# A change to a kernel

A Trainium2 kernel in Tile for eight cores. Each change is traced through the code before it is run; then its result is given, and at the end why.

## The inputs

From the reference program:

~~~python
D_MODEL = 2048
BATCH = 1
SEQ = 256
DEPTH = 1
POOL_WINDOWS = (2, 4, 8, 16)
POOL_GROUPS = 4
POOL_WIDTH = D_MODEL // 2
POOL_GROUP_DIM = POOL_WIDTH // POOL_GROUPS
GLA_HEADS = 4
GLA_KEY_DIM = D_MODEL // 2
GLA_VALUE_DIM = D_MODEL
GLA_HEAD_K = GLA_KEY_DIM // GLA_HEADS
GLA_HEAD_V = GLA_VALUE_DIM // GLA_HEADS
GLA_GATE_RANK = 16
GLA_GATE_TAU = 16.0
GLA_CHUNK = 64
D_FF = -(-8 * D_MODEL // (3 * 256)) * 256
N_BRANCHES = 2
EPS = 1e-6
IN_SIZES = (POOL_WIDTH, GLA_KEY_DIM, GLA_KEY_DIM, GLA_VALUE_DIM, GLA_GATE_RANK, GLA_VALUE_DIM, N_BRANCHES * D_MODEL)
D_IN = sum(IN_SIZES)
kernel_name = "hybrid_pool_gla_gated_block"
_drawn_inputs = setup_float32
def setup_float32(seed: int = 0) -> dict:
    key = jax.random.key(0)
    ks = jax.random.split(key, 20)
    f32 = jnp.float32
    L = DEPTH
    def nrm(k, shape, fan_in):
        return jax.random.normal(k, shape, f32) * (fan_in ** -0.5)
    def gain(k, shape):
        return 1.0 + 0.05 * jax.random.normal(k, shape, f32)
    return {
        "x": jax.random.normal(ks[0], (BATCH, SEQ, D_MODEL), f32),
        "norm_mix_pre": gain(ks[1], (L, D_MODEL)),
        "w_in": nrm(ks[2], (L, D_MODEL, D_IN), D_MODEL),
        "w_gate_up": nrm(ks[3], (L, GLA_GATE_RANK, GLA_KEY_DIM), GLA_GATE_RANK),
        "b_gate": 0.1 * jax.random.normal(ks[4], (L, GLA_KEY_DIM), f32),
        "w_pool": nrm(ks[5], (L, POOL_GROUPS, POOL_GROUP_DIM, POOL_GROUP_DIM), POOL_GROUP_DIM),
        "pool_scale": gain(ks[6], (L, POOL_WIDTH)),
        "gla_norm": gain(ks[7], (L, GLA_HEAD_V)),
        "w_branch_a": nrm(ks[8], (L, POOL_WIDTH, D_MODEL), POOL_WIDTH),
        "w_branch_b": nrm(ks[9], (L, GLA_VALUE_DIM, D_MODEL), GLA_VALUE_DIM),
        "b_branch_gates": 0.01 * jax.random.normal(ks[10], (L, N_BRANCHES, D_MODEL), f32),
        "w_out": nrm(ks[11], (L, D_MODEL, D_MODEL), D_MODEL),
        "norm_mix_post": gain(ks[12], (L, D_MODEL)),
        "norm_ffn_pre": gain(ks[13], (L, D_MODEL)),
        "w_ffn_gate": nrm(ks[14], (L, D_MODEL, D_FF), D_MODEL),
        "w_ffn_up": nrm(ks[15], (L, D_MODEL, D_FF), D_MODEL),
        "w_ffn_down": nrm(ks[16], (L, D_FF, D_MODEL), D_FF),
        "norm_ffn_post": gain(ks[17], (L, D_MODEL)),
    }
def setup_float32(seed=0):
    import zlib
    import numpy as np
    out = dict(_drawn_inputs(seed))
    spreads = {}
    factors = {'b_gate': 2.943, 'b_branch_gates': 8.0}
    for name, (base, spread) in spreads.items():
        noise = np.random.default_rng([zlib.crc32(name.encode()), seed]).standard_normal(out[name].shape)
        drawn = base * np.exp(spread * noise) if base else spread * noise
        out[name] = __import__('jax').numpy.asarray(drawn.astype(out[name].dtype))
    for name, factor in factors.items():
        out[name] = (out[name] * factor).astype(out[name].dtype)
    return out
def setup_inputs():
    return {k: jnp.asarray(v).astype(jnp.bfloat16) for k, v in setup_float32(0).items()}
~~~

## The kernel

This version passes the check below.

~~~python
import numpy as np
import concourse.bass as bass
from concourse import mybir
C8 = ("core_a", "core_b", "hbm")
F32 = mybir.dt.float32
BF = mybir.dt.bfloat16
I32 = mybir.dt.int32
U8 = mybir.dt.uint8
A = mybir.AluOpType
ACT = mybir.ActivationFunctionType
GROUPS = [list(range(8))]
EPS = 1e-6
D = 2048
P = 128
WINS = (2, 4, 8, 16)
SIZES = (64, 32, 16, 8, 4, 2, 1)
def input_shard_spec():
    return {
        "w_gate_up": (None, None, C8),
        "b_gate": (None, C8),
        "w_pool": (None, ("core_a", "core_b"), None, "hbm"),
        "pool_scale": (None, C8),
        "gla_norm": (None, "hbm"),
        "w_branch_a": (None, None, C8),
        "w_branch_b": (None, None, C8),
        "b_branch_gates": (None, None, C8),
        "w_out": (None, C8, None),
        "w_ffn_gate": (None, None, C8),
        "w_ffn_up": (None, None, C8),
        "w_ffn_down": (None, C8, None),
    }
def _consts():
    import ml_dtypes
    bf = ml_dtypes.bfloat16
    t = np.arange(P)
    cm = np.zeros((P, 9, P), np.float32)
    mk = np.zeros((P, 8, P), np.uint8)
    for l, s in enumerate(SIZES):
        for i in range(P):
            r = (i // (2 * s)) * 2 * s + s - 1
            if i > r:
                cm[r + 1 : i + 1, l, i] = 1
                mk[r - s + 1 : r + 1, l, i] = 1
            else:
                cm[i + 1 : r + 1, l, i] = 1
    cm[:, 7, :] = t[:, None] > t[None, :]
    cm[:, 8, :] = t[:, None] <= t[None, :]
    mk[:, 7, :] = np.eye(P)
    cm /= 16.0
    pool = np.zeros((8, P, 384), np.float32)
    for c in range(8):
        w = WINS[c // 2]
        full = np.zeros((256, 256), np.float32)
        for i in range(256):
            lo = max(i + 1 - w, 0)
            full[lo : i + 1, i] = 1.0 / (i + 1 - lo)
            full[i, i] -= 1.0
        pool[c, :, :256] = full[:128]
        pool[c, :, 256:] = full[128:, 128:]
    b8 = (t[:, None] // 8 == t[None, :] // 8).astype(np.float32)
    ident = np.eye(P, dtype=np.float32)
    return (
        cm.reshape(P, 9 * P).astype(bf),
        mk.reshape(P, 8 * P),
        pool.reshape(8 * P, 384).astype(bf),
        b8,
        ident,
        ident.astype(bf),
    )
def kernel(tc, ins, outs):
    nc = tc.nc
    cm_np, mk_np, pool_np, b8_np, idf_np, idb_np = _consts()
    cm_d = nc.inline_tensor(cm_np, "c_levels")
    mk_d = nc.inline_tensor(mk_np, "c_masks")
    pl_d = nc.inline_tensor(pool_np, "c_pool")
    b8_d = nc.inline_tensor(b8_np, "c_grp")
    idf_d = nc.inline_tensor(idf_np, "c_idf")
    idb_d = nc.inline_tensor(idb_np, "c_idb")
    x = ins["x"][0]
    w_in = ins["w_in"][0]
    out = outs[0][0]
    from contextlib import ExitStack
    with ExitStack() as st:
        sb = st.enter_context(tc.sbuf_pool(name="sb", bufs=1))
        ps = st.enter_context(tc.psum_pool(name="ps", bufs=8))
        st.enter_context(tc.manual_schedule(engines={mybir.EngineType.PE}))
        def bank(dt=F32):
            return ps.tile([P, 512 if dt == F32 else 1024], dt, tag="b", name="bank")
        cnt = [0]
        def sbt(shape, dt=BF, name=None, **kw):
            cnt[0] += 1
            size = int(np.prod(shape[1:])) * (4 if dt in (F32, I32) else 2)
            if name is None and size >= 256:
                kw = {"tag": f"r{size}", "bufs": 5}
            return sb.tile(shape, dt, name=name or f"t{cnt[0]}", **kw)
        def after(inst, *others, sync=True):
            kind = mybir.DependencyClass.Sync if sync else mybir.DependencyClass.NoSync
            for o in others:
                tc.add_manual_dep(
                    inst.ins, o.ins.name,
                    mybir.DependencyInfo(kind, mybir.DependencyReason.DATA), reason="order",
                )
        table = [None]
        since = []
        def use_table(name):
            i = nc.scalar.preload_act_table_set(name)
            after(i, *since, sync=False)
            since.clear()
            table[0] = i
        def act(*args, **kw):
            i = nc.scalar.activation(*args, **kw)
            after(i, table[0], sync=False)
            since.append(i)
            return i
        def rsqrt(dst, ssq, inv_n, n):
            t = sbt([P, n], F32)
            act(t[:], ssq, ACT.Ln, scale=inv_n, bias=epst[:])
            return act(dst, t[:], ACT.Exp, scale=-0.5)
        def newton(dst, ssq, inv_n, n):
            v = sbt([P, n], F32)
            y = sbt([P, n], F32)
            t = sbt([P, n], F32)
            nc.vector.tensor_scalar(v[:], ssq, inv_n, EPS, A.mult, A.add)
            nc.vector.tensor_scalar(
                t[:].bitcast(I32), v[:].bitcast(I32), 1, -1, A.logical_shift_right, A.bitwise_xor
            )
            nc.vector.tensor_tensor(y[:].bitcast(I32), t[:].bitcast(I32), magic[:, 0:n], A.add)
            for it in range(3):
                nc.vector.tensor_tensor(t[:], y[:], y[:], A.mult)
                nc.vector.tensor_tensor(t[:], t[:], v[:], A.mult)
                nc.vector.tensor_scalar(t[:], t[:], -0.5, 1.5, A.mult, A.add)
                nc.vector.tensor_tensor(dst if it == 2 else y[:], y[:], t[:], A.mult)
        def exchange(dst, src, pattern, mode, sizes=None, stream=None):
            with tc.collective(
                replica_groups=GROUPS, shared_outs=[dst], sems=1, stream=stream
            ) as cc:
                (recv,) = cc.sems
                inc = cc.remote_dma_broadcast_einops(
                    dst, src, remote_sem=recv, sizes=sizes, **{mode: pattern}
                )
                cc.wait_inc(recv, inc, acquire=[dst])
            return cc.last_trigger
        queue = []
        def ld(out_, in_, dep=None, depth=4):
            d = nc.sync.dma_start(out=out_, in_=in_, allow_slow_non_contiguous=True)
            if len(queue) >= depth:
                after(d, queue[-depth])
            if dep is not None:
                after(d, dep)
            queue.append(d)
            return d
        pid = nc.sync.partition_id()
        pidv = nc.vector.partition_id()
        gprow = sbt([16, P], BF, "gprow")
        nc.scalar.dma_start(out=gprow[:], in_=ins["norm_mix_pre"][0].rearrange("(a p) -> a p", p=P))
        idb = sbt([P, P], BF, "idb")
        nc.scalar.dma_start(out=idb[:], in_=idb_d[:, :])
        x_sb = [sbt([P, D], BF, f"x{h}", tag="xs", bufs=2) for h in range(2)]
        def load_x(h):
            for u, eng in ((0, nc.scalar), (1, nc.sync)):
                cs = slice(u * 1024, u * 1024 + 1024)
                eng.dma_start(out=x_sb[h][:, cs], in_=x[h * P : (h + 1) * P, cs])
        load_x(0)
        glr_own = sbt([P, 2, 16], BF, "glr_own")
        nc.sync.dma_start(
            out=glr_own[:],
            in_=w_in[bass.ds(pid * 256, 256), 5120:5136].rearrange("(a p) c -> p a c", p=P),
        )
        idf = sbt([P, P], F32, "idf")
        nc.scalar.dma_start(out=idf[:], in_=idf_d[:, :])
        wgu = sbt([33, P], BF, "wgu")
        nc.gpsimd.memset(wgu[:], 0.0)
        nc.scalar.dma_start(out=wgu[0:16, :], in_=ins["w_gate_up"][0])
        nc.scalar.dma_start(out=wgu[32:33, :], in_=ins["b_gate"][:, :])
        def wcol(base, n, tile_, step=4, dep=None):
            for a in range(0, 16, step):
                ld(
                    tile_[:, a : a + step, :],
                    w_in[a * P : (a + step) * P, bass.ds(base + pid * n, n)].rearrange(
                        "(a p) c -> p a c", p=P
                    ),
                    dep,
                )
        wq = sbt([P, 16, P], BF, "wq", tag="wq")
        wcol(1024, P, wq, 8)
        wk = sbt([P, 16, P], BF, "wk", tag="wk")
        wcol(2048, P, wk, 8)
        load_x(1)
        cm = sbt([P, 9, P], BF, "cm")
        ld(cm[:].rearrange("p a b -> p (a b)"), cm_d[:, :])
        wp = sbt([P, 16, P], BF, "wp")
        wcol(0, P, wp, 8)
        plm = sbt([P, 384], BF, "plm")
        ld(plm[:], pl_d[bass.ds(pid * P, P), :])
        mk = sbt([P, 8, P], U8, "mk")
        ld(mk[:].rearrange("p a b -> p (a b)"), mk_d[:, :])
        wv = sbt([P, 16, 256], BF, "wv", tag="wv")
        wcol(3072, 256, wv)
        gnorm = sbt([P, 2], BF, "gnorm")
        ld(gnorm[:], ins["gla_norm"][0].rearrange("(a p) -> p a", p=P))
        pscale = sbt([P, 1], BF, "pscale")
        ld(pscale[:], ins["pool_scale"][0].rearrange("(p o) -> p o", o=1))
        wpool = sbt([P, 2, P], BF, "wpool")
        ld(wpool[:], ins["w_pool"][0, 0].rearrange("(a p) c -> p a c", p=P))
        wr = sbt([P, 16, 256], BF, "wr", tag="wr")
        wcol(5136, 256, wr)
        bgate = sbt([P, 2, 256], BF, "bgate")
        ld(bgate[:], ins["b_branch_gates"][0:1].broadcast_to([P, 2, 256]))
        wg = [sbt([P, 16, 256], BF, f"wg{n}", tag=f"wg{n}") for n in range(2)]
        wcol(7184, 256, wg[0])
        wcol(9232, 256, wg[1])
        wa = sbt([P, 8, 256], BF, "wa", tag="wq")
        wb = sbt([P, 16, 256], BF, "wb")
        wo = sbt([P, 2, D], BF, "wo", tag="wr")
        x_own = sbt([P, 2, 256], BF, "x_own")
        b8 = sbt([P, P], F32, "b8")
        gains = {nm: sbt([P, 256], BF, nm) for nm in ("norm_mix_post", "norm_ffn_pre", "norm_ffn_post")}
        wgu_f = [
            [sbt([P, 16, 256 if jp < 2 else 192], BF, f"w{nm}{jp}") for nm in ("gate", "up")]
            for jp in range(3)
        ]
        wd2 = [sbt([P, 2, D], BF, f"wd{n}", tag=t) for n, t in enumerate(("wv", "wg0", "wg1"))]
        wd = [wd2[j // 2][:, j % 2] for j in range(6)]
        def load_wa(dep=None):
            src = ins["w_branch_a"][0].rearrange("(a p) c -> p a c", p=P)
            for a in range(0, 8, 4):
                ld(wa[:, a : a + 4], src[:, a : a + 4], dep)
        def load_wb(dep=None):
            src = ins["w_branch_b"][0].rearrange("(a p) c -> p a c", p=P)
            for a in range(0, 16, 4):
                ld(wb[:, a : a + 4], src[:, a : a + 4], dep)
        def load_wo(dep=None):
            src = ins["w_out"][0].rearrange("(a p) c -> p a c", p=P)
            for k in range(2):
                for c in range(2):
                    cs = slice(c * 1024, c * 1024 + 1024)
                    ld(wo[:, k, cs], src[:, k, cs], dep)
            ld(b8[:], b8_d[:, :])
            for h in range(2):
                ld(
                    x_own[:, h, :],
                    x[bass.ds(pid * 16 + h * P, 16), :].rearrange("p (f n) -> (p f) n", f=8),
                )
            for nm, g in gains.items():
                ld(g[:], ins[nm][0:1].rearrange("o (f n) -> o f n", f=8).broadcast_to([16, 8, 256]))
        wsrc = [ins[nm][0].rearrange("(a p) c -> p a c", p=P) for nm in ("w_ffn_gate", "w_ffn_up")]
        wd_v = ins["w_ffn_down"][0]
        def load_gu(jp, dep=None):
            lo, n = jp * 256, (256 if jp < 2 else 192)
            for i in range(2):
                for a in range(0, 16, 4):
                    ld(wgu_f[jp][i][:, a : a + 4, :], wsrc[i][:, a : a + 4, lo : lo + n], dep)
        def load_down(dep=None):
            for a in range(5):
                for c in range(2):
                    cs = slice(c * 1024, c * 1024 + 1024)
                    ld(wd[a][:, cs], wd_v[a * P : (a + 1) * P, cs], dep)
            ld(wd[5][0:64, :], wd_v[640:704, :], dep)
        load_wa()
        load_wb()
        epst = sbt([P, 1], F32, "epst")
        nc.vector.memset(epst[:], EPS)
        use_table("natural_log_exp_and_others")
        onesb = sbt([P, 1], BF, "onesb")
        nc.vector.memset(onesb[:], 1.0)
        magic = sbt([P, 8], I32, "magic")
        nc.vector.memset(magic[:], 0x5F3759DF + 1)
        wglr = sbt([P, 8, 2, 16], BF, "wglr")
        exchange(wglr[:], glr_own[:], "R p a c -> S p R a c", "repeat")
        gpf = sbt([P, 16], F32, "gpf")
        pt = bank(BF)
        nc.tensor.transpose(pt[:, 0:16], gprow[:], idb[0:16, 0:16])
        nc.vector.tensor_copy(gpf[:], pt[:, 0:16])
        gnf = sbt([P, 2], F32, "gnf")
        psf = sbt([P, 1], F32, "psf")
        H = range(2)
        hT = [sbt([P, 16, P], BF, f"hT{h}") for h in H]
        rx = [sbt([P, 1], F32, f"rx{h}") for h in H]
        Rb = [sbt([P, P], F32, f"Rb{h}") for h in H]
        V = [sbt([P, 256], BF, f"V{h}") for h in H]
        qT = [sbt([P, P], BF, f"qT{h}") for h in H]
        kT = [sbt([P, P], BF, f"kT{h}") for h in H]
        lsg = [sbt([P, P], BF, f"lsg{h}") for h in H]
        E = [sbt([P, 8, P], BF, f"E{h}") for h in H]
        Yk = [sbt([P, 8, P], BF, f"Yk{h}") for h in H]
        Yq = [sbt([P, 8, P], BF, f"Yq{h}") for h in H]
        pn = [sbt([P, P], BF, f"pn{h}") for h in H]
        pay1 = [sbt([P, 256 + 128 * h], BF, f"pay1{h}") for h in H]
        ev1 = [sbt([P, 8, 256 + 128 * h], BF, f"ev1{h}") for h in H]
        AT = [sbt([P, 128 + 128 * h], BF, f"AT{h}") for h in H]
        dT = [sbt([P, 2, P], BF, f"dT{h}") for h in H]
        sr = [sbt([P, 2, P], F32, f"sr{h}") for h in H]
        gt = [[sbt([P, 256], F32, f"gt{h}{n}") for n in range(2)] for h in H]
        pay2 = [sbt([P, 386], BF, f"pay2{h}") for h in H]
        ev2 = [sbt([P, 8, 386], BF, f"ev2{h}") for h in H]
        rh = [sbt([P, 4], F32, f"rh{h}") for h in H]
        ga = [sbt([P, 256], F32, f"ga{h}") for h in H]
        mb = [sbt([P, 256], BF, f"mb{h}") for h in H]
        mixp = [sbt([P, D], BF, f"mixp{h}", tag="mp", bufs=2) for h in H]
        ev3 = [sbt([P, 8, 256], BF, f"ev3{h}", tag="ev3", bufs=2) for h in H]
        x1 = [sbt([P, 256], F32, f"x1{h}") for h in H]
        h2 = [sbt([P, 256], BF, f"h2{h}") for h in H]
        pay4 = [sbt([P, 2, 8, 16], BF, f"pay4{h}") for h in H]
        ev4 = [sbt([P, 8, 2, 8, 16], BF, f"ev4{h}", tag="xs", bufs=2) for h in H]
        aT = [sbt([P, 6, P], BF, f"aT{h}") for h in H]
        fp = [sbt([P, D], BF, f"fp{h}", tag="mp", bufs=2) for h in H]
        ev5 = [sbt([P, 8, 256], BF, f"ev5{h}", tag="ev3", bufs=2) for h in H]
        ev6 = [sbt([P, 8, 256], BF, f"ev6{h}", tag="ev3", bufs=2) for h in H]
        def log_sigmoid(dst, src, n):
            za = sbt([P, n], F32)
            act(za[:], src, ACT.Abs)
            act(za[:], za[:], ACT.Exp, scale=-1.0)
            act(za[:], za[:], ACT.Ln, bias=1.0)
            nc.vector.scalar_tensor_tensor(dst, src, 0.0, za[:], A.min, A.subtract)
        def prep(h):
            junk = sbt([P, D], BF, f"junk{h}", tag="mp", bufs=2)
            ssx = sbt([P, 1], F32)
            act(junk[:], x_sb[h][:], ACT.Square, accum_out=ssx[:])
            for a in range(0, 16, 4):
                pt = bank(BF)
                for j in range(4):
                    nc.tensor.transpose(
                        pt[:, j * P : (j + 1) * P], x_sb[h][:, (a + j) * P : (a + j + 1) * P], idb[:]
                    )
                nc.vector.tensor_tensor(
                    hT[h][:, a : a + 4, :],
                    pt[:, 0:512].rearrange("p (a t) -> p a t", a=4),
                    gpf[:, a : a + 4].unsqueeze(2).broadcast_to([P, 4, P]),
                    A.mult,
                )
            rsqrt(rx[h][:], ssx[:], 1.0 / D, 1)
        def bcast_r(h):
            rxb = sbt([P, P], F32)
            nc.vector.tensor_copy(rxb[:], rx[h][:].broadcast_to([P, P]))
            b = bank()
            nc.tensor.matmul(b[:, 0:P], rxb[:], idf[:], start=True, stop=True)
            nc.vector.tensor_copy(Rb[h][:], b[:, 0:P])
        def natural(w, n, h):
            b = bank()
            for k in range(16):
                nc.tensor.matmul(b[:, 0:n], hT[h][:, k, :], w[:, k, :], start=(k == 0), stop=(k == 15))
            return b
        def tform(w, lo, h, b, off=0):
            for k in range(16):
                nc.tensor.matmul(
                    b[:, off : off + P], w[:, k, lo : lo + P], hT[h][:, k, :], start=(k == 0), stop=(k == 15)
                )
        def v_proj(h):
            b = natural(wv, 256, h)
            nc.scalar.activation(V[h][:], b[:, 0:256], ACT.Copy, scale=rx[h][:])
        def q_proj(h):
            b = bank()
            tform(wq, 0, h, b)
            nc.vector.scalar_tensor_tensor(qT[h][:], b[:, 0:P], 1.0 / 16.0, Rb[h][:], A.mult, A.mult)
        def k_proj(h):
            b = bank()
            tform(wk, 0, h, b)
            nc.vector.tensor_tensor(kT[h][:], b[:, 0:P], Rb[h][:], A.mult)
        glrT = [sbt([33, P], BF, f"glrT{h}") for h in H]
        for h in H:
            nc.gpsimd.memset(glrT[h][:], 0.0)
            nc.gpsimd.memset(glrT[h][32:33, :], 1.0)
            nc.gpsimd.memset(pay1[h][:, 0:P], 0.0)
        def glr_proj(h):
            b = bank()
            for k in range(16):
                nc.tensor.matmul(
                    b[0:16, 0:P], wglr[:, k // 2, k % 2, :], hT[h][:, k, :], start=(k == 0), stop=(k == 15)
                )
            nc.vector.tensor_tensor(glrT[h][0:16, :], b[0:16, 0:P], Rb[h][0:16, :], A.mult)
        def decay(h):
            b = bank()
            nc.tensor.matmul(b[:, 0:P], glrT[h][:], wgu[:], start=True, stop=True)
            log_sigmoid(lsg[h][:], b[:, 0:P], P)
        def levels(h):
            for g in range(2):
                gs = slice(g * 4, g * 4 + 4)
                b = bank()
                for j in range(4):
                    l = g * 4 + j
                    nc.tensor.matmul(
                        b[:, j * P : (j + 1) * P], lsg[h][:], cm[:, l + h if l == 7 else l, :],
                        start=True, stop=True,
                    )
                act(E[h][:, gs, :], b[:, :].rearrange("p (a t) -> p a t", a=4), ACT.Exp)
                for Y_, src in ((Yk, kT), (Yq, qT)):
                    nc.vector.tensor_tensor(
                        Y_[h][:, gs, :], E[h][:, gs, :],
                        src[h][:].unsqueeze(1).broadcast_to([P, 4, P]), A.mult,
                    )
        def scores(h):
            for l in (7, 0, 1, 2, 3, 4, 5, 6):
                if l in (7, 0, 4):
                    b = bank()
                    off = 0
                else:
                    off += P
                lh, rhs = (Yk[h][:, l, :], Yq[h][:, l, :]) if l < 7 else (kT[h][:], qT[h][:])
                nc.tensor.matmul(b[:, off : off + P], lh, rhs, start=True, stop=True)
                nc.vector.copy_predicated(pay1[h][:, 0:P], mk[:, l, :], b[:, off : off + P])
            if h:
                b = bank()
                nc.tensor.matmul(b[:, 0:P], Yk[0][:, 7, :], Yq[1][:, 7, :], start=True, stop=True)
                nc.scalar.copy(pay1[1][:, P : 2 * P], b[:, 0:P])
        def p_proj(h):
            b = natural(wp, P, h)
            nc.scalar.activation(pn[h][:], b[:, 0:P], ACT.Copy, scale=rx[h][:])
        def pool(h):
            b = bank()
            nc.tensor.matmul(b[:, 0:P], pn[0][:], plm[:, h * P : (h + 1) * P], start=True, stop=(h == 0))
            if h:
                nc.tensor.matmul(b[:, 0:P], pn[1][:], plm[:, 256:384], start=False, stop=True)
            nc.scalar.copy(pay1[h][:, 128 * (h + 1) : 128 * (h + 2)], b[:, 0:P])
        def pair_sum(h):
            w = 256 + 128 * h
            own = ev1[h][:].rearrange("p (g z) c -> p g (z c)", z=2)[:, bass.ds(pidv // 2, 1), :].rearrange(
                "p o c -> p (o c)"
            )
            nc.vector.tensor_tensor(AT[h][:], own[:, 0 : w - P], own[:, w : 2 * w - P], A.add)
            nc.vector.tensor_copy(dT[h][:], own.rearrange("p (z c) -> p z c", z=2)[:, :, w - P : w])
        def r_proj(h):
            b = bank()
            for vb in range(2):
                tform(wr, vb * P, h, b, vb * P)
            xr = sbt([P, 2, P], F32)
            nc.vector.tensor_tensor(
                xr[:], b[:, 0:256].rearrange("p (a t) -> p a t", a=2),
                Rb[h][:].unsqueeze(1).broadcast_to([P, 2, P]), A.mult,
            )
            log_sigmoid(sr[h][:].rearrange("p a t -> p (a t)"), xr[:].rearrange("p a t -> p (a t)"), 256)
            act(sr[h][:], sr[h][:], ACT.Exp)
            for vb in range(2):
                nc.vector.scalar_tensor_tensor(
                    sr[h][:, vb, :], sr[h][:, vb, :], gnf[:, vb : vb + 1], xr[:, vb, :], A.mult, A.mult
                )
        def gate_proj(h, n):
            b = natural(wg[n], 256, h)
            xg = sbt([P, 256], F32)
            nc.vector.scalar_tensor_tensor(xg[:], b[:, 0:256], rx[h][:], bgate[:, n, :], A.mult, A.add)
            log_sigmoid(gt[h][n][:], xg[:], 256)
            act(gt[h][n][:], gt[h][n][:], ACT.Exp)
        def o_proj(h):
            o2 = sbt([P, 2, P], BF, f"o2{h}")
            b = bank()
            for vb in range(2):
                vs = slice(vb * P, (vb + 1) * P)
                if h == 0:
                    nc.tensor.matmul(b[:, vs], V[0][:, vs], AT[0][:], start=True, stop=True)
                else:
                    nc.tensor.matmul(b[:, vs], V[0][:, vs], AT[1][:, P:256], start=True, stop=False)
                    nc.tensor.matmul(b[:, vs], V[1][:, vs], AT[1][:, 0:P], start=False, stop=True)
            nc.scalar.activation(o2[:], b[:, 0:256].rearrange("p (a t) -> p a t", a=2), ACT.Square)
            nc.vector.tensor_tensor(
                pay2[h][:, 0:256], b[:, 0:256], sr[h][:].rearrange("p a t -> p (a t)"), A.mult
            )
            b = bank()
            for kb in range(2):
                nc.tensor.matmul(b[:, 0:P], wpool[:, kb, :], dT[h][:, kb, :], start=(kb == 0), stop=(kb == 1))
            nc.scalar.activation(pay2[h][:, 256:384], b[:, 0:P], ACT.Copy, scale=psf[:])
            b = bank()
            for vb in range(2):
                nc.tensor.matmul(b[:, 0:1], o2[:, vb, :], onesb[:], start=(vb == 0), stop=(vb == 1))
            nc.vector.tensor_copy(pay2[h][:, 384:385], b[:, 0:1])
            nc.vector.tensor_tensor(pay2[h][:, 385:386], b[:, 0:1], pay2[h][:, 384:385], A.subtract)
            return exchange(ev2[h][:], pay2[h][:], "R p c -> S p R c", "repeat", stream=f"s{h}")
        def head_norm(h):
            ssq = sbt([P, 4], F32)
            sv = ev2[h][:, :, 384:386].rearrange("p (a z) o -> p a z o", z=2)
            nc.vector.tensor_reduce(ssq[:], sv, mybir.AxisListType.XY, A.add)
            rsqrt(rh[h][:], ssq[:], 1.0 / 512, 4)
        def branch_a(h):
            ba = bank()
            for R in range(8):
                nc.tensor.matmul(ba[:, 0:256], ev2[h][:, R, 256:384], wa[:, R, :], start=(R == 0), stop=(R == 7))
            nc.vector.tensor_tensor(ga[h][:], gt[h][0][:], ba[:, 0:256], A.mult)
        def branch_b(h):
            yb = sbt([P, 256], F32)
            for hd in range(4):
                bb = bank()
                for q in range(4):
                    R, vb = 2 * hd + q // 2, q % 2
                    nc.tensor.matmul(
                        bb[:, 0:256], ev2[h][:, R, vb * P : (vb + 1) * P], wb[:, 2 * R + vb, :],
                        start=(q == 0), stop=(q == 3),
                    )
                if hd == 0:
                    nc.vector.tensor_scalar(yb[:], bb[:, 0:256], rh[h][:, 0:1], None, A.mult)
                elif hd < 3:
                    nc.vector.scalar_tensor_tensor(
                        yb[:], bb[:, 0:256], rh[h][:, hd : hd + 1], yb[:], A.mult, A.add
                    )
                else:
                    nc.vector.tensor_tensor(yb[:], gt[h][1][:], yb[:], A.mult)
                    nc.vector.tensor_tensor(yb[:], yb[:], ga[h][:], A.add)
                    y3 = sbt([P, 256], F32)
                    nc.vector.scalar_tensor_tensor(
                        y3[:], bb[:, 0:256], rh[h][:, 3:4], gt[h][1][:], A.mult, A.mult
                    )
                    nc.vector.tensor_tensor(mb[h][:], yb[:], y3[:], A.add)
        def out_proj(h):
            pt = bank(BF)
            for j in range(2):
                nc.tensor.transpose(pt[:, j * P : (j + 1) * P], mb[h][:, j * P : (j + 1) * P], idb[:])
            mT = sbt([P, 256], BF)
            nc.vector.tensor_copy(mT[:], pt[:, 0:256])
            for c in range(4):
                b = bank()
                for kb in range(2):
                    nc.tensor.matmul(
                        b[:, :], mT[:, kb * P : (kb + 1) * P], wo[:, kb, c * 512 : (c + 1) * 512],
                        start=(kb == 0), stop=(kb == 1),
                    )
                if c % 2 == 0:
                    nc.scalar.copy(mixp[h][:, c * 512 : (c + 1) * 512], b[:, :])
                else:
                    nc.vector.tensor_copy(mixp[h][:, c * 512 : (c + 1) * 512], b[:, :])
            return exchange(
                ev3[h][:], mixp[h][:], "R (S p) (f n) -> S (p f) R n", "rearrange", {"f": 8}, f"s{h}"
            )
        def own_sum(ev):
            b = bank()
            for R in range(8):
                nc.tensor.matmul(b[:, 0:256], idb[:], ev[:, R, :], start=(R == 0), stop=(R == 7))
            return b
        def group_rsqrt(src, fn):
            sq = sbt([P, 256], F32)
            s = sbt([P, 1], F32)
            nc.scalar.activation(sq[:], src, ACT.Square, accum_out=s[:])
            g = bank()
            nc.tensor.matmul(g[:, 0:1], b8[:], s[:], start=True, stop=True)
            r = sbt([P, 1], F32)
            fn(r[:], g[:, 0:1], 1.0 / D, 1)
            return r
        def mix_norm(h):
            b = own_sum(ev3[h])
            r1 = group_rsqrt(b[:, 0:256], newton if h else rsqrt)
            t = sbt([P, 256], F32)
            nc.vector.scalar_tensor_tensor(t[:], b[:, 0:256], r1[:], gains["norm_mix_post"][:], A.mult, A.mult)
            nc.vector.tensor_tensor(x1[h][:], t[:], x_own[:, h, :], A.add)
        def ffn_norm(h):
            r2 = group_rsqrt(x1[h][:], newton if h else rsqrt)
            nc.vector.scalar_tensor_tensor(h2[h][:], x1[h][:], r2[:], gains["norm_ffn_pre"][:], A.mult, A.mult)
        def ffn_send(h):
            pt = bank(BF)
            for j in range(2):
                nc.tensor.transpose(pt[:, j * P : (j + 1) * P], h2[h][:, j * P : (j + 1) * P], idb[:])
            nc.vector.tensor_copy(
                pay4[h][:], pt[:, 0:256].rearrange("q (j p f) -> q j f p", j=2, f=8)
            )
            return exchange(ev4[h][:], pay4[h][:], "R q j f p -> S q R j f p", "repeat", stream=f"s{h}")
        wcomb = sbt([P, 16, P], BF, "wcomb", tag="wk")
        def combine():
            for a in range(0, 16, 4):
                for n in range(2):
                    nc.vector.tensor_copy(
                        wcomb[:, a : a + 4, n * 64 : n * 64 + 64], wgu_f[2][n][:, a : a + 4, 128:192]
                    )
        def gate_up(h, jp):
            b = bank()
            if jp < 2:
                blocks = [(j * 256 + n * P, wgu_f[jp][n], j * P) for j in range(2) for n in range(2)]
            else:
                blocks = [(0, wgu_f[2][0], 0), (P, wgu_f[2][1], 0), (256, wcomb, 0)]
            for off, w, lo in blocks:
                for k in range(16):
                    nc.tensor.matmul(
                        b[:, off : off + P], w[:, k, lo : lo + P],
                        ev4[h][:, :, k % 2, k // 2, :], start=(k == 0), stop=(k == 15),
                    )
            nb = 2 if jp < 2 else 1
            v = b[:, 0 : nb * 256].rearrange("p (j n t) -> p j n t", j=nb, n=2)
            sg = sbt([P, 2, P], F32)
            act(sg[:, 0:nb, :], v[:, :, 0, :], ACT.Silu)
            nc.vector.tensor_tensor(aT[h][:, 2 * jp : 2 * jp + nb, :], sg[:, 0:nb, :], v[:, :, 1, :], A.mult)
            if jp == 2:
                act(sg[0:64, 1, :], b[0:64, 256:384], ACT.Silu)
                nc.vector.tensor_tensor(aT[h][0:64, 5, :], sg[0:64, 1, :], b[64:128, 256:384], A.mult)
        def down(h, cs=range(4)):
            for c in cs:
                b = bank()
                for j in range(6):
                    mw = P if j < 5 else 64
                    nc.tensor.matmul(
                        b[:, :], aT[h][0:mw, j, :], wd[j][0:mw, c * 512 : (c + 1) * 512],
                        start=(j == 0), stop=(j == 5),
                    )
                if c % 2 == 0:
                    nc.scalar.copy(fp[h][:, c * 512 : (c + 1) * 512], b[:, :])
                else:
                    nc.vector.tensor_copy(fp[h][:, c * 512 : (c + 1) * 512], b[:, :])
        def send5(h):
            exchange(
                ev5[h][:], fp[h][:], "R (S p) (f n) -> S (p f) R n", "rearrange", {"f": 8}, f"s{h}"
            )
        def final(h):
            b = own_sum(ev5[h])
            r = group_rsqrt(b[:, 0:256], rsqrt if h else newton)
            t = sbt([P, 256], F32)
            nc.vector.scalar_tensor_tensor(t[:], b[:, 0:256], r[:], gains["norm_ffn_post"][:], A.mult, A.mult)
            y = sbt([P, 256], BF)
            nc.vector.tensor_tensor(y[:], t[:], x1[h][:], A.add)
            exchange(ev6[h][:], y[:], "R q n -> S q R n", "repeat", stream=f"s{h}")
            nc.sync.dma_start(
                out=out[h * P : (h + 1) * P, :].rearrange("(R p) (f n) -> (p f) R n", p=16, f=8),
                in_=ev6[h][:],
            )
        def send1(h):
            return exchange(ev1[h][:], pay1[h][:], "R p c -> S p R c", "repeat", stream=f"s{h}")
        prep(0)
        bcast_r(0)
        q_proj(0)
        glr_proj(0)
        k_proj(0)
        decay(0)
        prep(1)
        bcast_r(1)
        levels(0)
        q_proj(1)
        glr_proj(1)
        scores(0)
        k_proj(1)
        decay(1)
        p_proj(0)
        pool(0)
        send1(0)
        p_proj(1)
        pool(1)
        levels(1)
        v_proj(0)
        scores(1)
        trig = send1(1)
        load_wo(trig)
        nc.vector.tensor_copy(gnf[:], gnorm[:])
        nc.vector.tensor_copy(psf[:], pscale[:])
        v_proj(1)
        pair_sum(0)
        r_proj(0)
        r_proj(1)
        o_proj(0)
        gate_proj(0, 0)
        pair_sum(1)
        o_proj(1)
        load_gu(0)
        gate_proj(0, 1)
        head_norm(0)
        branch_a(0)
        branch_b(0)
        gate_proj(1, 0)
        trig = out_proj(0)
        load_gu(1)
        gate_proj(1, 1)
        head_norm(1)
        branch_a(1)
        branch_b(1)
        mix_norm(0)
        out_proj(1)
        ffn_norm(0)
        trig = ffn_send(0)
        load_gu(2, trig)
        load_down()
        use_table("silu_and_others")
        gate_up(0, 0)
        mix_norm(1)
        gate_up(0, 1)
        ffn_norm(1)
        combine()
        gate_up(0, 2)
        ffn_send(1)
        gate_up(1, 0)
        gate_up(1, 1)
        gate_up(1, 2)
        use_table("natural_log_exp_and_others")
        down(0)
        send5(0)
        down(1, (0, 1))
        final(0)
        down(1, (2, 3))
        send5(1)
        final(1)
~~~

## The check

Each version is built for the chip and then run in the instruction-level simulator with its race detector on. The run must end, and the outputs must be finite and agree with the reference within bounds. A version can fail by a data race, a semaphore race, a deadlock, NaN or inf, wrong values, a read of memory that it has not written, or a refusal by the build. The simulator fills memory that was never written with NaN and refuses most reads of bytes that still belong to an earlier tile. Tile gives a tile its slot at its first write; tiles of one tag take their slots in the order in which the code first writes them, while other ready work may be reordered; a deadlock over slots is found when the kernel is built.

## Change 1, to the kernel above

~~~diff
--- before.py
+++ after.py
@@ -34,7 +34,7 @@
     bf = ml_dtypes.bfloat16
     t = np.arange(P)
     cm = np.zeros((P, 9, P), np.float32)
-    mk = np.zeros((P, 8, P), np.uint8)
+    mk = np.zeros((P, 8, P), np.float32)
     for l, s in enumerate(SIZES):
         for i in range(P):
             r = (i // (2 * s)) * 2 * s + s - 1
@@ -61,7 +61,7 @@
     ident = np.eye(P, dtype=np.float32)
     return (
         cm.reshape(P, 9 * P).astype(bf),
-        mk.reshape(P, 8 * P),
+        mk.reshape(P, 8 * P).astype(bf),
         pool.reshape(8 * P, 384).astype(bf),
         b8,
         ident,
@@ -91,7 +91,7 @@
             cnt[0] += 1
             size = int(np.prod(shape[1:])) * (4 if dt in (F32, I32) else 2)
             if name is None and size >= 256:
-                kw = {"tag": f"r{size}", "bufs": 5}
+                kw = {"tag": f"r{size}", "bufs": 4}
             return sb.tile(shape, dt, name=name or f"t{cnt[0]}", **kw)
         def after(inst, *others, sync=True):
             kind = mybir.DependencyClass.Sync if sync else mybir.DependencyClass.NoSync
@@ -166,6 +166,7 @@
             out=glr_own[:],
             in_=w_in[bass.ds(pid * 256, 256), 5120:5136].rearrange("(a p) c -> p a c", p=P),
         )
+        load_x(1)
         idf = sbt([P, P], F32, "idf")
         nc.scalar.dma_start(out=idf[:], in_=idf_d[:, :])
         wgu = sbt([33, P], BF, "wgu")
@@ -183,27 +184,30 @@
                 )
         wq = sbt([P, 16, P], BF, "wq", tag="wq")
         wcol(1024, P, wq, 8)
+        cm = sbt([P, 9, P], BF, "cm")
+        ld(cm[:].rearrange("p a b -> p (a b)"), cm_d[:, :])
         wk = sbt([P, 16, P], BF, "wk", tag="wk")
         wcol(2048, P, wk, 8)
-        load_x(1)
-        cm = sbt([P, 9, P], BF, "cm")
-        ld(cm[:].rearrange("p a b -> p (a b)"), cm_d[:, :])
+        mk = sbt([P, 8, P], BF, "mk")
+        ld(mk[:].rearrange("p a b -> p (a b)"), mk_d[:, :])
         wp = sbt([P, 16, P], BF, "wp")
         wcol(0, P, wp, 8)
         plm = sbt([P, 384], BF, "plm")
         ld(plm[:], pl_d[bass.ds(pid * P, P), :])
-        mk = sbt([P, 8, P], U8, "mk")
-        ld(mk[:].rearrange("p a b -> p (a b)"), mk_d[:, :])
         wv = sbt([P, 16, 256], BF, "wv", tag="wv")
         wcol(3072, 256, wv)
+        wr = sbt([P, 16, 256], BF, "wr", tag="wr")
+        wcol(5136, 256, wr)
         gnorm = sbt([P, 2], BF, "gnorm")
-        ld(gnorm[:], ins["gla_norm"][0].rearrange("(a p) -> p a", p=P))
+        nc.scalar.dma_start(
+            out=gnorm[:], in_=ins["gla_norm"][0].rearrange("(a p) -> p a", p=P), allow_slow_non_contiguous=True
+        )
         pscale = sbt([P, 1], BF, "pscale")
-        ld(pscale[:], ins["pool_scale"][0].rearrange("(p o) -> p o", o=1))
+        nc.scalar.dma_start(
+            out=pscale[:], in_=ins["pool_scale"][0].rearrange("(p o) -> p o", o=1), allow_slow_non_contiguous=True
+        )
         wpool = sbt([P, 2, P], BF, "wpool")
         ld(wpool[:], ins["w_pool"][0, 0].rearrange("(a p) c -> p a c", p=P))
-        wr = sbt([P, 16, 256], BF, "wr", tag="wr")
-        wcol(5136, 256, wr)
         bgate = sbt([P, 2, 256], BF, "bgate")
         ld(bgate[:], ins["b_branch_gates"][0:1].broadcast_to([P, 2, 256]))
         wg = [sbt([P, 16, 256], BF, f"wg{n}", tag=f"wg{n}") for n in range(2)]
@@ -211,15 +215,15 @@
         wcol(9232, 256, wg[1])
         wa = sbt([P, 8, 256], BF, "wa", tag="wq")
         wb = sbt([P, 16, 256], BF, "wb")
-        wo = sbt([P, 2, D], BF, "wo", tag="wr")
+        wo = sbt([P, 2, D], BF, "wo", tag="wv")
         x_own = sbt([P, 2, 256], BF, "x_own")
         b8 = sbt([P, P], F32, "b8")
         gains = {nm: sbt([P, 256], BF, nm) for nm in ("norm_mix_post", "norm_ffn_pre", "norm_ffn_post")}
         wgu_f = [
-            [sbt([P, 16, 256 if jp < 2 else 192], BF, f"w{nm}{jp}") for nm in ("gate", "up")]
-            for jp in range(3)
+            [sbt([P, 16, 256 if jp < 1 else 448], BF, f"w{nm}{jp}") for nm in ("gate", "up")]
+            for jp in range(2)
         ]
-        wd2 = [sbt([P, 2, D], BF, f"wd{n}", tag=t) for n, t in enumerate(("wv", "wg0", "wg1"))]
+        wd2 = [sbt([P, 2, D], BF, f"wd{n}", tag=t) for n, t in enumerate(("wr", "wg0", "wg1"))]
         wd = [wd2[j // 2][:, j % 2] for j in range(6)]
         def load_wa(dep=None):
             src = ins["w_branch_a"][0].rearrange("(a p) c -> p a c", p=P)
@@ -246,10 +250,10 @@
         wsrc = [ins[nm][0].rearrange("(a p) c -> p a c", p=P) for nm in ("w_ffn_gate", "w_ffn_up")]
         wd_v = ins["w_ffn_down"][0]
         def load_gu(jp, dep=None):
-            lo, n = jp * 256, (256 if jp < 2 else 192)
+            lo, n, st_ = (0, 256, 4) if jp < 1 else (256, 448, 2)
             for i in range(2):
-                for a in range(0, 16, 4):
-                    ld(wgu_f[jp][i][:, a : a + 4, :], wsrc[i][:, a : a + 4, lo : lo + n], dep)
+                for a in range(0, 16, st_):
+                    ld(wgu_f[jp][i][:, a : a + st_, :], wsrc[i][:, a : a + st_, lo : lo + n], dep)
         def load_down(dep=None):
             for a in range(5):
                 for c in range(2):
@@ -258,6 +262,7 @@
             ld(wd[5][0:64, :], wd_v[640:704, :], dep)
         load_wa()
         load_wb()
+        load_wo()
         epst = sbt([P, 1], F32, "epst")
         nc.vector.memset(epst[:], EPS)
         use_table("natural_log_exp_and_others")
@@ -281,7 +286,7 @@
         qT = [sbt([P, P], BF, f"qT{h}") for h in H]
         kT = [sbt([P, P], BF, f"kT{h}") for h in H]
         lsg = [sbt([P, P], BF, f"lsg{h}") for h in H]
-        E = [sbt([P, 8, P], BF, f"E{h}") for h in H]
+        E = [sbt([P, 8, P], BF, f"E{h}", tag=f"E{h}") for h in H]
         Yk = [sbt([P, 8, P], BF, f"Yk{h}") for h in H]
         Yq = [sbt([P, 8, P], BF, f"Yq{h}") for h in H]
         pn = [sbt([P, P], BF, f"pn{h}") for h in H]
@@ -360,15 +365,15 @@
         for h in H:
             nc.gpsimd.memset(glrT[h][:], 0.0)
             nc.gpsimd.memset(glrT[h][32:33, :], 1.0)
-            nc.gpsimd.memset(pay1[h][:, 0:P], 0.0)
         def glr_proj(h):
             b = bank()
             for k in range(16):
                 nc.tensor.matmul(
                     b[0:16, 0:P], wglr[:, k // 2, k % 2, :], hT[h][:, k, :], start=(k == 0), stop=(k == 15)
                 )
+            return b
+        def decay(h, b):
             nc.vector.tensor_tensor(glrT[h][0:16, :], b[0:16, 0:P], Rb[h][0:16, :], A.mult)
-        def decay(h):
             b = bank()
             nc.tensor.matmul(b[:, 0:P], glrT[h][:], wgu[:], start=True, stop=True)
             log_sigmoid(lsg[h][:], b[:, 0:P], P)
@@ -383,25 +388,34 @@
                         start=True, stop=True,
                     )
                 act(E[h][:, gs, :], b[:, :].rearrange("p (a t) -> p a t", a=4), ACT.Exp)
+        def scale_qk(h):
+            for g in range(2):
+                gs = slice(g * 4, g * 4 + 4)
                 for Y_, src in ((Yk, kT), (Yq, qT)):
                     nc.vector.tensor_tensor(
                         Y_[h][:, gs, :], E[h][:, gs, :],
                         src[h][:].unsqueeze(1).broadcast_to([P, 4, P]), A.mult,
                     )
         def scores(h):
-            for l in (7, 0, 1, 2, 3, 4, 5, 6):
-                if l in (7, 0, 4):
-                    b = bank()
-                    off = 0
-                else:
-                    off += P
-                lh, rhs = (Yk[h][:, l, :], Yq[h][:, l, :]) if l < 7 else (kT[h][:], qT[h][:])
-                nc.tensor.matmul(b[:, off : off + P], lh, rhs, start=True, stop=True)
-                nc.vector.copy_predicated(pay1[h][:, 0:P], mk[:, l, :], b[:, off : off + P])
+            pm = sbt([P, 8, P], BF, f"pm{h}", tag=f"E{h}")
+            for g in range(2):
+                b = bank()
+                for j in range(4):
+                    l = 4 * g + j
+                    lh, rhs = (Yk[h][:, l, :], Yq[h][:, l, :]) if l < 7 else (kT[h][:], qT[h][:])
+                    nc.tensor.matmul(b[:, j * P : (j + 1) * P], lh, rhs, start=True, stop=True)
+                nc.vector.tensor_tensor(
+                    pm[:, 4 * g : 4 * g + 4, :], b[:, :].rearrange("p (a t) -> p a t", a=4),
+                    mk[:, 4 * g : 4 * g + 4, :], A.mult,
+                )
+            return pm
+        def score_sum(h, pm):
+            b = bank()
+            for l in range(8):
+                nc.tensor.matmul(b[:, 0:P], idb[:], pm[:, l, :], start=(l == 0), stop=(l == 7))
             if h:
-                b = bank()
-                nc.tensor.matmul(b[:, 0:P], Yk[0][:, 7, :], Yq[1][:, 7, :], start=True, stop=True)
-                nc.scalar.copy(pay1[1][:, P : 2 * P], b[:, 0:P])
+                nc.tensor.matmul(b[:, P : 2 * P], Yk[0][:, 7, :], Yq[1][:, 7, :], start=True, stop=True)
+            nc.scalar.copy(pay1[h][:, 0 : P + h * P], b[:, 0 : P + h * P])
         def p_proj(h):
             b = natural(wp, P, h)
             nc.scalar.activation(pn[h][:], b[:, 0:P], ACT.Copy, scale=rx[h][:])
@@ -553,14 +567,14 @@
             for a in range(0, 16, 4):
                 for n in range(2):
                     nc.vector.tensor_copy(
-                        wcomb[:, a : a + 4, n * 64 : n * 64 + 64], wgu_f[2][n][:, a : a + 4, 128:192]
+                        wcomb[:, a : a + 4, n * 64 : n * 64 + 64], wgu_f[1][n][:, a : a + 4, 384:448]
                     )
         def gate_up(h, jp):
             b = bank()
             if jp < 2:
                 blocks = [(j * 256 + n * P, wgu_f[jp][n], j * P) for j in range(2) for n in range(2)]
             else:
-                blocks = [(0, wgu_f[2][0], 0), (P, wgu_f[2][1], 0), (256, wcomb, 0)]
+                blocks = [(0, wgu_f[1][0], 256), (P, wgu_f[1][1], 256), (256, wcomb, 0)]
             for off, w, lo in blocks:
                 for k in range(16):
                     nc.tensor.matmul(
@@ -607,56 +621,58 @@
         def send1(h):
             return exchange(ev1[h][:], pay1[h][:], "R p c -> S p R c", "repeat", stream=f"s{h}")
         prep(0)
+        prep(1)
+        g0 = glr_proj(0)
+        g1 = glr_proj(1)
         bcast_r(0)
+        bcast_r(1)
+        decay(0, g0)
+        decay(1, g1)
         q_proj(0)
-        glr_proj(0)
+        q_proj(1)
+        levels(0)
         k_proj(0)
-        decay(0)
-        prep(1)
-        bcast_r(1)
-        levels(0)
-        q_proj(1)
-        glr_proj(1)
-        scores(0)
+        scale_qk(0)
+        levels(1)
         k_proj(1)
-        decay(1)
+        scale_qk(1)
+        p0 = scores(0)
         p_proj(0)
+        p1 = scores(1)
+        p_proj(1)
+        score_sum(0, p0)
         pool(0)
         send1(0)
-        p_proj(1)
+        score_sum(1, p1)
         pool(1)
-        levels(1)
+        send1(1)
         v_proj(0)
-        scores(1)
-        trig = send1(1)
-        load_wo(trig)
+        v_proj(1)
         nc.vector.tensor_copy(gnf[:], gnorm[:])
         nc.vector.tensor_copy(psf[:], pscale[:])
-        v_proj(1)
+        r_proj(0)
         pair_sum(0)
-        r_proj(0)
         r_proj(1)
         o_proj(0)
+        pair_sum(1)
         gate_proj(0, 0)
-        pair_sum(1)
         o_proj(1)
         load_gu(0)
         gate_proj(0, 1)
+        gate_proj(1, 0)
+        gate_proj(1, 1)
         head_norm(0)
         branch_a(0)
         branch_b(0)
-        gate_proj(1, 0)
-        trig = out_proj(0)
-        load_gu(1)
-        gate_proj(1, 1)
         head_norm(1)
         branch_a(1)
+        out_proj(0)
         branch_b(1)
+        out_proj(1)
+        load_gu(1)
         mix_norm(0)
-        out_proj(1)
         ffn_norm(0)
         trig = ffn_send(0)
-        load_gu(2, trig)
         load_down()
         use_table("silu_and_others")
         gate_up(0, 0)
~~~

### Trace

1. Hunks in order.
   - `_consts`: `mk` becomes float, then bf16.
   - `sbt`: unnamed tiles of 256 bytes or more get 4 slots per `r{size}` tag, was 5.
   - Loads: `load_x(1)` and `cm` move earlier. `mk` becomes a bf16 tile and loads earlier. `wr` loads before `wpool`. `gnorm` and `pscale` go to the scalar queue.
   - `wo` takes tag `wv`, and `wd2[0]` takes tag `wr`.
   - `wgu_f`: two pairs, widths 256 and 448; `load_gu` follows.
   - `load_wo()` runs at once, without a dependency.
   - `E{h}` gets an explicit tag, which the new `pm{h}` shares.
   - The memset of `pay1[h][:, 0:P]` goes.
   - `glr_proj` returns its bank and `decay` reads it. `levels` is split, giving `scale_qk`.
   - `scores` multiplies by the mask into `pm`; `score_sum` adds the levels on TensorE.
   - `combine` and `gate_up` take new indices.
   - The call order at the bottom changes.

2. Mask. `mk` holds 0 and 1, both exact in bf16. The host array is [128, 1024] bf16, and the tile [P, 8, P] BF is viewed as [P, 1024], so dtype and shape match in the `ld`. Does any other reader expect uint8? The only reader was `copy_predicated`, which is removed. The new reader is `tensor_tensor(pm..., b..., mk[...], A.mult)`: one PSUM input, one SBUF input, an SBUF output, all shaped [128, 4, 128]. The Trainium skill's PSUM page limits VectorE to one PSUM tensor input and lets it read any dtype there, so the operation is legal.

3. Is summing equal to predicated overwriting? Take query i=5. Level s=4 (l=4): r=(5//8)*8+3=3, so keys 0..3. Level s=2 (l=5): r=4+1=5, and i>r is false, so none. Level s=1 (l=6): r=4, so key 4. The diagonal gives key 5. Larger s: s=8 has r=7, none. The union is 0..5, each key once. For i=127, level s=64 gives keys 0..63, s=32 gives 64..95, and so on down to key 126, then the diagonal. Each entry therefore has at most one nonzero term. The identity matmul adds zeros to one bf16 value, so the result equals the former bf16 copy.

4. Can a masked-out entry be inf or NaN, so that 0 times it is NaN? `lsg` is a log-sigmoid, at most zero, and the entries of `cm` are nonnegative, so `E` lies in [0,1]. `Yk` and `Yq` are therefore no larger than `kT` and `qT`, and the products are finite. All 512 columns of `b` are written by j=0..3 before the multiply. Closed.

5. `score_sum` banks. Eight matmuls accumulate into `b[:, 0:P]` with start at l=0 and stop at l=7. For h=1, one `start=True` matmul then writes `b[:, P:2P]`. It clears the bits of the whole bank. Does that harm the sum? The Trainium skill's PSUM page says that only bits are cleared and data stays, and the first group is already complete because TensorE order is the code order. `nc.scalar.copy` then reads 128 or 256 columns, all written.

6. `pay1` coverage without the memset. For h=0 the copy writes 0:128 and `pool(0)` writes 128:256, of 256 columns. For h=1 the copy writes 0:256 and `pool(1)` writes 256:384, of 384. Every byte that `send1` reads is written first, and `pair_sum` sees the same layout.

7. Tag `E{h}` with one slot. `E0` is first written in `levels(0)` and last read in `scale_qk(0)`. `pm0` is first written in `scores(0)`, later in code. Does anything between need `pm0` while `E0` is still wanted? The TensorE order is levels(0), k_proj(0), levels(1), k_proj(1), scores(0). The scores matmuls need `Yk` and `Yq`, which are made from `E0`, and nothing reads `E0` afterwards; level 7 is taken from `Yk[0]` and `Yq[1]`. The slot frees without a cycle, and both tiles are 2048 bytes.

8. `glr_proj` and the eight banks. prep(0) and prep(1) use four banks each, all released by VectorE copies into `hT`. Then come g0, g1 and the two `bcast_r` banks. `glrT` needs g0 and `Rb[0]`. `Rb[0]` needs a bank and its matmul, issued before `decay(0, g0)`'s own matmul. At most four banks are held here, so no bank waits on a later TensorE instruction. `wglr` must arrive by exchange first, and nothing in that exchange needs TensorE.

9. Four temporaries per tag. 512-byte tiles in order: rxb0, rxb1, za0, za1, then mT and y. 1024-byte tiles: r_proj gives xr and za, gate_proj gives xg and za, branch_b gives yb and y3, norms give sq and t, gate_up gives sg. Does any first write in tag order wait on a tile whose last reader lies later in TensorE order? xr0, za0, xr1, za1 fill the four slots. Their last readers are scalar and vector work using `gnf`, which comes from a separate scalar-queue load. The next, xg, takes za0's slot. `yb` of half 0 needs `ev2` and its four head groups, and `y3` follows in the same function. Run in code order, at most two or three are live at once. No cycle appears.

10. Weight slots and the `ld` chain, where each load waits for the fourth before it. `wa` needs `wq` released, after `q_proj(1)`. `wo` now needs `wv` released, after `v_proj(1)`. Does anything up to `v_proj(1)` need a load queued behind `wo`? Those steps use wq, wk, cm, mk, wp, plm and wv, all queued ahead, and behind `wo` come only the FFN weights. `wd2[0]` needs `wr` free after `r_proj(1)`; wg0 and wg1 free after `gate_proj(1, 0)` and `gate_proj(1, 1)`. All precede `gate_up`, and `wr` itself loads before `wa`. Every tile in `wv` and `wr` is 8192 bytes. The dropped `trig` dependencies ordered loads into tiles that no exchange writes, so no data order is lost.

11. FFN indices. D_FF is 5632, so 704 per core. `load_gu(1)` covers 256..703, width 448, in eight steps of two. `gate_up` jp=1 reads 0..255 of it (256..511); jp=2 reads 256..383 (512..639); `combine` reads 384..447 (640..703). These match `aT` blocks 0..5 and the `wd` rows.

12. Space. `mk` grows from 1024 to 2048 bytes. One slot fewer saves 512 and 1024 bytes. `wgu_f` was 4·8192+2·6144=45056 and is now 2·8192+2·14336=45056. `pm` adds nothing. The net is 512 bytes less.

13. Exchanges. Order per stream: s0 has ev1, ev2, ev3, ev4, ev5, ev6 of half 0, and s1 the same for half 1, as in the old order. `out_proj(0)` now follows `branch_a(1)`, which needs `ev2[1]`; that was sent by `o_proj(1)` well before on every core. Tag `mp` still goes junk0, junk1, mixp0, mixp1, fp0, fp1. Tag `ev3` keeps its order too, and `ev4` follows x0 and x1, whose readers end in `prep`.

14. Activation tables. All four `gate_proj` calls and both `head_norm` calls still precede `use_table("silu_and_others")`. `mix_norm(1)` and `ffn_norm(1)` use `newton`. No Ln or Exp slips under the wrong set.

15. Weighing. No step ended in a fault. The riskiest new access is `pm{h}` in the slot of `E{h}`, closed because `scale_qk(h)` holds the last read of `E[h]` and comes before `scores(h)`. Next is the early `load_wo()`, closed because nothing up to `v_proj(1)` is queued behind it. The forecast is that the version passes; what doubt remains is slot scheduling with four buffers.

Verdict before the run: it passes the check (chance of passing: 87 in 100).

### Result

The version passed the check.

## Why change 1 passed

A near version read memory that it had not written, or went out of bounds:

~~~text
concourse.bass_interp.WorkerFailure: Worker process crashed during simulation: 1 (exit code 1), 2 (exit code 1), 3 (exit code 1), 4 (exit code 1), 5 (exit code 1), 6 (exit code 1), 7 (exit code 1), 8 (exit code 1)
Worker 1 raised RuntimeError: Attempt to read data for sbuf tensor kT0_227 (id: 59) accessed memory that's uninitialized
(The other workers' errors are in this exception's `raised`, and on stderr.)
~~~

From that version to this one:

~~~diff
--- before.py
+++ after.py
@@ -389,4 +389,7 @@
                     )
                 act(E[h][:, gs, :], b[:, :].rearrange("p (a t) -> p a t", a=4), ACT.Exp)
+        def scale_qk(h):
+            for g in range(2):
+                gs = slice(g * 4, g * 4 + 4)
                 for Y_, src in ((Yk, kT), (Yq, qT)):
                     nc.vector.tensor_tensor(
@@ -630,6 +633,8 @@
         levels(0)
         k_proj(0)
+        scale_qk(0)
         levels(1)
         k_proj(1)
+        scale_qk(1)
         p0 = scores(0)
         p_proj(0)
~~~

It holds because `scale_qk` is its own function and is called after `k_proj`. The new order runs `levels(0)` before `k_proj(0)`, and `k_proj` is the only writer of `kT[h]`: `nc.vector.tensor_tensor(kT[h][:], b[:, 0:P], Rb[h][:], A.mult)`.

In the near version the loop `for Y_, src in ((Yk, kT), (Yq, qT)):` still belonged to `levels`. There `levels(0)` multiplied `E[0]` by a `kT[0]` that no earlier instruction in the code had written. Tile orders accesses by the order in which the code makes them, so the later write counts as following that read and cannot supply it. The message says exactly this: `kT0_227` "accessed memory that's uninitialized".

Hunk 1 moves the loop under `def scale_qk(h):`, and hunk 2 calls `scale_qk(0)` after `k_proj(0)` and `scale_qk(1)` after `k_proj(1)`. The other source is safe, as `q_proj(0)` and `q_proj(1)` both precede `levels(0)`. `levels` now reads only `lsg[h]`, written by `decay`, and `cm`.

In the kernel before the change the loop stood inside `levels` without harm, because `k_proj(0)` and `k_proj(1)` each came before their `levels` call. The deciding rule, write before read in code order, comes from the code and the message.

On a chip. No chip run of this version is shown, and a pass in the simulator leaves that open.

The trace in hindsight. The forecast was right. No step tested the deciding read: step 7 lists k_proj(0) ahead of scores(0) and takes Yk as "made from `E0`", without asking who writes kT first; step 15 ranks `pm{h}` riskiest.
False steps:
- Step 8, "At most four banks are held here": prep(1)'s four may still be held when g0 starts, which makes at least five; they are released by VectorE copies that need no later TensorE work, so its conclusion stands.
- Step 9, "Their last readers are scalar and vector work using `gnf`": za0 and za1 end in log_sigmoid's vector subtract, without gnf.
- Step 10, "behind `wo` come only the FFN weights": b8, x_own and three gains also follow, first read from mix_norm(0) on, so its conclusion stands.

The pass settles step 15's doubt about four buffers in this build.

To carry over. When producers are reordered and a helper reads several tiles, list each tile it reads and find its first writer in the new call order. Here `levels` could go ahead of `k_proj` only once its `kT` reads were split out.
